# A change to a kernel

A Trainium2 kernel in raw Bass. Each change is traced through the code before it is run; then its result is given, and at the end why.

## The inputs

From the reference program:

~~~python
D_MODEL = 1024
BATCH = 1
SEQ = 256
DEPTH = 2
GRID_W = 64
CTX_LEN = 256
N_MIXERS = 4
Q_BLOCK = 128
ROPE_BASE = 10000.0
EPS = 1e-6
ADA_CHUNKS = 6
RET_HEADS = 4
RET_DK = D_MODEL // RET_HEADS
RET_DV = 2 * RET_DK
RET_CHUNK = 128
DIFF_HEADS = 8
DIFF_DH = D_MODEL // (2 * DIFF_HEADS)
DIFF_DV = 2 * DIFF_DH
NA_HEADS = 16
NA_DH = D_MODEL // NA_HEADS
NA_WIN_H = 8
NA_WIN_W = 16
MLA_HEADS = 16
MLA_Q_RANK = 256
MLA_KV_RANK = 128
MLA_NOPE = 64
MLA_ROPE = 32
MLA_V = 64
MLA_QK = MLA_NOPE + MLA_ROPE
FFN_HIDDEN = -(-8 * D_MODEL // (3 * 256)) * 256
N_MIXERS_2 = 2
D_FF = 4 * D_MODEL
CONV_WIDTH = 31
CONV_DIM = D_MODEL
MLSTM_INNER = 2 * D_MODEL
MLSTM_HEADS = 4
MLSTM_HEAD_DIM = MLSTM_INNER // MLSTM_HEADS
QKV_CONV_WIDTH = 5
CHUNK = 128
N_A = (DEPTH + 1) // 2
N_B = DEPTH // 2
ALPHA = (2 * DEPTH) ** 0.25
BETA = (8 * DEPTH) ** -0.25
LN_EPS = 1e-5
_drawn_inputs = setup_inputs
def setup_inputs(seed=0):
    out = dict(first_inputs(seed))
    for name, value in second_inputs(seed + 1).items():
        if name != "x":
            out[name + "_2"] = value
    return out
def setup_inputs(seed=0):
    import zlib
    import numpy as np
    out = dict(_drawn_inputs(seed))
    spreads = {}
    factors = {'ret_norm_g': 8.0,
     'diff_q_norm_g': 8.0,
     'diff_k_norm_g': 8.0,
     'diff_lambda': 8.0,
     'diff_subln_g': 24.052,
     'ada_b_2': 2.995,
     'conv_b_pw1_2': 8.0,
     'conv_b_dw_2': 8.0,
     'conv_ln_g_2': 35.719,
     'conv_ln_b_2': 41.824,
     'conv_b_pw2_2': 22.635,
     'ml_b_conv_2': 8.0,
     'ml_b_o_2': 26.115,
     'ml_gn_g_2': 28.546,
     'ml_skip_2': 28.586}
    for name, (base, spread) in spreads.items():
        noise = np.random.default_rng([zlib.crc32(name.encode()), seed]).standard_normal(out[name].shape)
        drawn = base * np.exp(spread * noise) if base else spread * noise
        out[name] = __import__('jax').numpy.asarray(drawn.astype(out[name].dtype))
    for name, factor in factors.items():
        out[name] = (out[name] * factor).astype(out[name].dtype)
    return out
~~~

## The kernel

This version passes the check below. Parts that the changes do not touch are left out, as marked.

~~~python
import math
from contextlib import ExitStack
import numpy as np
import concourse.bass as bass
from concourse import mybir
P = 128
D = 1024
LAT = 256
CTX = 256
TOK = LAT + CTX
DC = D // P
GRID_W = 64
RET_HEADS, RET_DK, RET_DV = 4, 256, 512
DIFF_HEADS, DIFF_DH, DIFF_DV = 8, 64, 128
# ... lines 15 to 24 left out
CONV_IN = CONV_ROWS * ROW_PADDED + CTX + 2 * CONV_PAD
CONV_OUT = CONV_IN - 2 * CONV_PAD
CONV_CTX = CONV_ROWS * ROW_PADDED
ML_INNER, ML_HEADS, ML_DH, ML_TAPS = 2048, 4, 512, 5
MLC = ML_INNER // P
ML_IN = LAT + CTX + 2 * (ML_TAPS - 1)
# ... lines 31 to 42 left out
FIRST = {}
# ... lines 44 to 60 left out
SLOTS = 4
LOOKAHEAD = SLOTS - 1
ADA_FIRST = 16
ADA_VECTOR = 11
# ... lines 65 to 75 left out
def program(nc, weights, ada, c_rows_d, x_t, ctx2_t, vecs_d, consts_d, ret_rope_d, ret_decay_d, diff_tab_d, lam_d,
# ... lines 77 to 84 left out
    with ctx:
# ... lines 86 to 88 left out
        K = 1024
# ... lines 90 to 92 left out
        X = at("x_res", [P, DC, TOK], 48 * K)
        H_AT, ARENA, TMP_AT, CONST_AT = 64 * K, 96 * K, 192 * K, 202 * K
        HHI = at("h_hi", [P, DC, TOK], H_AT, F32R)
        HLO = at("h_lo", [P, DC, TOK], H_AT + 16 * K, F32R)
        TMP = at("tmp", [P, 2560], TMP_AT)
# ... lines 98 to 171 left out
        ROWS = at("ml_rows", [36, 16, 512], ARENA + 32 * K)
        MPTS = [[at("ml_p_f0", [P, 4, LAT], TMP_AT), at("ml_p_b0", [P, 4, LAT], TMP_AT + 4 * K)],
                [at("ml_p_f1", [P, 4, LAT], ARENA + 56 * K), at("ml_p_b1", [P, 4, LAT], ARENA + 60 * K)]]
        def MPT(h, d):
            return MPTS[h % 2][d][:, :, :]
# ... lines 177 to 180 left out
        COLS_AT = 4 * 512
        M_COLS, M_TRI = TMP[:, COLS_AT:COLS_AT + 48], TMP[:, COLS_AT + 256:COLS_AT + 512]
# ... lines 183 to 192 left out
        o_by_head = o_spill.rearrange("p t (d h n) -> p t d h n", d=2, h=ML_HEADS)
        PS = [ctx.enter_context(nc.psum_tensor(f"bank{i}", [P, 512], F32)) for i in range(8)]
        sems = {}
        def S(name):
            if name not in sems:
                sems[name] = ctx.enter_context(nc.semaphore(name))
            return sems[name]
# ... lines 200 to 206 left out
        STREAMS = ((0, slice(0, LAT)), (1, slice(LAT, TOK)))
# ... lines 208 to 241 left out
        def _(sp):
# ... lines 243 to 259 left out
            def load_phase(ph, n_ada=0, g0=0, area=None, goes_on=False, at_tile=0):
                n0 = FIRST[ph] + SLOTS + LOOKAHEAD + at_tile
# ... lines 262 to 265 left out
                def step(t, s, with_ada):
                    slot = (n0 + s) % SLOTS
                    sp.wait_ge(S("w_lo_done"), t + (n0 + 1 - SLOTS))
                    sp.dma_start(RAW[:, slot, :], weights[t + n0]).then_inc(raw_full[slot], 16)
# ... lines 270 to 288 left out
            sp.dma_start(x_spill, X[:, :, :]).then_inc(S("stored"), 16)
# ... lines 290 to 297 left out
            sp.dma_start(X[:, :, :], x_spill).then_inc(S("x_back"), 16)
# ... lines 299 to 315 left out
            sp.dma_start(out_d, X[:, :, 0:LAT]).then_inc(S("stored"), 16)
            sp.wait_ge(S("stored"), 48)
        @block.gpsimd
        def _(pool):
            pool.dma_start(VECS[:, :], vecs_d).then_inc(S("vecs_in"), 16)
            pool.dma_start(X[:, :, :], x_t).then_inc(S("x_in"), 16)
# ... lines 322 to 358 left out
            pool.dma_start(X[:, :, LAT:TOK], ctx2_t).then_inc(S("x_in"), 16)
# ... lines 360 to 382 left out
            pool.dma_start(X[:, 0:3, LAT:TOK], w_gate_d).then_inc(S("ml_tables_in"), 16)
# ... lines 384 to 396 left out
            pool.dma_start(ROWS[0:36, 10, :], sel_d).then_inc(S("v_back"), 16)
            pool.wait_ge(S("rows_done"), 1)
            pool.dma_start(tmp(4)[:, 256:512], consts_d[2:4].rearrange("a p n -> p a n")).then_inc(S("tri_in"), 16)
            pool.wait_ge(S("rb_copy"), 8)
            for g in range(2):
                pool.wait_ge(S(f"o_spilled{g}"), 32)
            for h in range(ML_HEADS):
# ... lines 404 to 407 left out
            pool.wait_ge(S("ml_scores_done"), ML_HEADS)
# ... lines 409 to 416 left out
        def _(pe):
# ... lines 418 to 474 left out
                        last = split_mm(PS[o][:, 0:T], w(slot, o * P, P), (hi[:, k, 0:T], lo[:, k, 0:T]),
                                        k == 0, k == n - 1)
                        if k == n - 1 and o < DC - 1:
                            last.then_inc(S("bank_done"), 1)
                    last.then_inc(S("tile_done"), 1)
            def gemm_tokens(ph, group, n_k, hi, lo, n_t, bank0, first_wait):
                g0 = FIRST[ph] + group * n_k
                for k in range(n_k):
                    slot = (g0 + k) % SLOTS
                    pe.wait_ge(S("w_lo_done"), g0 + k + 1)
                    for t in range(n_t):
                        tok = slice(t * P, (t + 1) * P)
                        for half in range(2):
                            if k == 0:
                                first_wait(2 * t + half)
                            last = split_mm(PS[bank0 + 2 * t + half][:, :], (hi[:, k, tok], lo[:, k, tok]),
                                            w(slot, half * 512, 512), k == 0, k == n_k - 1)
                            if k == n_k - 1 and (t, half) != (n_t - 1, 1):
                                last.then_inc(S("bank_done"), 1)
                    last.then_inc(S("tile_done"), 1)
            def square_sums(q, T, bank):
                for c in range(DC):
                    pe.wait_ge(S("sq_done"), q * DC + c + 1)
                    mm(PS[bank][:, 0:T], ONES[:, :], tmp(3 + c % 2, T), start=c == 0, stop=c == DC - 1)\
                        .then_inc(S("sq_used"), 1)
            def feature_sums(z, T, ready, ready_base, bank):
                for c in range(DC):
                    pe.wait_ge(S(ready), ready_base + c + 1)
                    last = mm(PS[bank][:, 0:T], ONES[:, :], z[:, c, 0:T], start=c == 0, stop=c == DC - 1)
                last.then_inc(S("ln_sum_done"), 1)
            pe.wait_ge(S("consts_in"), 48)
            square_sums(0, TOK, 0)
            pe.wait_ge(S("silu_c_done"), 1)
            for n in range(ADA_VECTOR, ADA_FIRST):
                pe.wait_ge(S(f"ada_first{n // 4}"), 16 * 4)
                col = 2 * (n - ADA_VECTOR)
                for k in range(DC):
                    last = mm(PS[7][:, col:col + 2], ADA_RAW[:, n, k * P:(k + 1) * P], vec("c_cols", 2 * k, 2),
                              start=k == 0, stop=k == DC - 1)
            last.then_inc(S("ada_pe_done"), 1)
            pe.wait_ge(S("var_done"), 1)
            gemm_rows("ret_qk", TOK, 0, ["qk_free"], 16)
            for grp in range(2):
                def rv_free(b, grp=grp):
                    if grp == 0:
                        pe.wait_ge(S("qk_free"), 8 + 8 + b + 1)
                    elif b == 0:
                        pe.wait_ge(S("v_free"), 8)
                gemm_tokens("ret_v", grp, 8, HHI, HLO, 4, 0, rv_free)
            pe.wait_ge(S("v_free"), 16)
# ... lines 525 to 531 stand in the diff
                    for j in range(2):
                        for d in range(2):
                            last = mm(PS[b][:, j * LAT:(j + 1) * LAT],
# ... lines 535 to 540 stand in the diff
                        pe.wait_ge(S("on_done"), 4 * (h - 1) + t + 1)
                    i0 = (t % 2) * P
                    keys = ((0, 0), (1, 1), (2, 2), (3, 3)) if t < 2 else ((4, 2), (5, 3))
                    for n, (a, v) in enumerate(keys):
                        last = mm(PS[3 + t][:, :], ATT[:, a, i0:i0 + P], RV[:, v, 512 * h:512 * (h + 1)],
                                  start=n == 0, stop=n == len(keys) - 1)
# ... lines 547 to 552 stand in the diff
                        pe.wait_ge(S("ret_y_done"), 4 * h + t)
                    for f in range(4):
                        last = nc.tensor.transpose(PS[7][:, f * P:(f + 1) * P], ON[:, t % 2, f * P:(f + 1) * P],
                                                   IDENT[:, :])
                    last.then_inc(S("on_t_done"), 1)
            pe.wait_ge(S("ret_y_done"), 16)
            gemm_cols("ret_out", TOK, YHI, YLO, "ret_y_lo_done", 0)
            def ffn(layer, T, q, m, xbase, in_free):
                pe.wait_ge(S("x_upd"), xbase - DC + 1)
                square_sums(q, T, 0)
                pe.wait_ge(S("var_done"), q + 1)
                gemm_rows(f"ffn{layer}_in", T, m, in_free)
                for name in in_free:
                    pe.wait_ge(S(name), 4 + 22)
                fhi, flo = (FHI, FLO) if layer == 0 else (FHI1, FLO1)
                gemm_cols(f"ffn{layer}_out", T, fhi, flo, "f_lo_done", FFN_C * layer)
            ffn(0, TOK, 1, 1, 8, ["ffn0_a_free", "ffn0_g_free"])
            pe.wait_ge(S("x_upd"), 16 - DC + 1)
            square_sums(2, TOK, 0)
            pe.wait_ge(S("var_done"), 3)
            g0 = FIRST["diff_qk"]
            for t in range(16 + 3):
                if t == 0:
                    for a in range(LOOKAHEAD):
                        pe.wait_ge(S("w_lo_done"), g0 + a + 1)
                    for k in range(DC):
                        pe.wait_ge(S("h_lo_done"), 2 * DC + k + 1)
                        for a in range(LOOKAHEAD):
                            last = split_mm(PS[a][:, :], w((g0 + a) % SLOTS, k * P, P), (HHI[:, k, :], HLO[:, k, :]),
                                            k == 0, k == DC - 1)
                            if k == DC - 1:
                                last.then_inc(S("tile_done"), 1)
                elif LOOKAHEAD <= t < 16:
                    T = TOK if t < 8 else LAT
                    slot = (g0 + t) % SLOTS
                    pe.wait_ge(S("w_lo_done"), g0 + t + 1)
                    if t >= 4:
                        pe.wait_ge(S("dqk_raw"), t - 3)
                    for k in range(DC):
                        last = split_mm(PS[t % 4][:, 0:T], w(slot, k * P, P), (HHI[:, k, 0:T], HLO[:, k, 0:T]),
                                        k == 0, k == DC - 1)
                    last.then_inc(S("tile_done"), 1)
                u = t - 1
                if u == 0:
                    pe.wait_ge(S("diff_tab_in"), 32)
                if 0 <= u < 16:
                    T = TOK if u < 8 else LAT
                    pe.wait_ge(S("dqk_sq"), u + 1)
                    if u >= 2:
# ... lines 602 to 621 left out
            for u in range(16 + 3):
                if u < 16:
# ... lines 624 to 626 left out
                    for m in range(2):
                        part = slice(64 * m, 64 * (m + 1))
                        mm(PS[2 * (u % 2) + m][:, :], DQ[part, h, t * P:(t + 1) * P], DK[part, h, :],
# ... lines 630 to 662 left out
            def conv_taps(t):
# ... lines 664 to 668 left out
                for out0, rows, in0, pitch, n in ((0, CONV_ROWS, 0, ROW_PADDED, GRID_W), (LAT, 1, CONV_CTX, CTX, CTX)):
# ... lines 670 to 681 left out
            def mlp(j, T, q, m, xbase):
                feature_sums(X, T, "x_upd", xbase, 0)
# ... lines 684 to 690 left out
                feature_sums(X, T, "x_upd", xbase + 16, 0)
# ... lines 692 to 705 left out
            def gate_part(part, f):
                return X[:, part, LAT + 16 * f:LAT + 16 * f + 16]
# ... lines 708 to 731 left out
                    pe.wait_ge(S("w_lo_done"), g0 + k + 1)
                    pe.wait_ge(S("xc_lo_done"), k + 1)
                    for o in range(DC):
                        last = split_mm(PS[o][:, :], w(slot, o * P, P), (XMHI[:, k, :], XMLO[:, k, :]),
                                        k == 0, k == MLC - 1)
                        if k == MLC - 1 and o < DC - 1:
                            last.then_inc(S("bank_done"), 1)
                    last.then_inc(S("tile_done"), 1)
                pe.wait_ge(S(kdone), 8 * (grp + 1))
            for grp in range(2):
                gemm_inner("ml_q", grp, 0, "q_done")
                for c in range(DC):
                    wg = gate_part(0, 8 * grp + c)
                    mm(PS[0][0:16, 0:LAT], wg, MQ[:, 8 * grp + c, :], start=c == 0, stop=c == DC - 1)\
                        .then_inc(S("gate_mm"), 1)
                for c in range(DC):
                    wg = gate_part(0, 8 * grp + c)
                    mm(PS[0][0:16, LAT:TOK], wg, MQC[:, c, :], start=c == 0, stop=c == DC - 1)\
                        .then_inc(S("gate_mm"), 1)
                pe.wait_ge(S("gate_acc"), 2 + grp)
            for grp in range(2):
                gemm_inner("ml_k", grp, 0, "k_done")
                for c in range(DC):
                    mm(PS[0][0:16, :], gate_part(1, 8 * grp + c), MK[:, 8 * grp + c, :], start=c == 0, stop=c == DC - 1)\
                        .then_inc(S("gate_mm"), 1)
                pe.wait_ge(S("gate_acc"), 4 + grp)
            def ml_scores(h):
                if h >= 2:
                    pe.wait_ge(S("ml_p"), 4 * (h - 1))
                for j in range(4):
                    for d in range(4):
                        last = mm(PS[2 * (h % 2) + j // 2][:, (j % 2) * LAT:(j % 2 + 1) * LAT],
                                  MK[:, 4 * h + d, j * P:(j + 1) * P], MQ[:, 4 * h + d, :],
                                  start=d == 0, stop=d == 3)
                last.then_inc(S("ml_scores_done"), 1)
            for g in range(2):
                mm(PS[4 + g][0:36, :], vec("gate_sel", 36 * g, 36)[0:16, :], tmp(4)[0:16, :], start=True, stop=True)\
                    .then_inc(S("gate_rows"), 1)
            for h in range(2):
                ml_scores(h)
            pe.wait_ge(S("rows_done"), 1)
            for d in range(2):
                part = slice(32 * d, 32 * d + 4)
                for j in range(6):
                    if d:
                        row = ROWS[part, 12 if j < 4 else 14, (j % 4) * P:(j % 4 + 1) * P]
                    else:
                        a = (CTX if j < 2 or j >= 4 else 0) + (j % 2) * P
                        row = ROWS[part, 5 if j < 4 else 6, a:a + P]
                    last = mm(PS[4 + 3 * d][:, (d * 6 + j) * 4:(d * 6 + j) * 4 + 4], row, IDENT[part, part],
# ... lines 782 to 792 stand in the diff
                       start=True, stop=True).then_inc(S("rb_mm"), 1)
            pe.wait_ge(S("rb_copy"), 8)
            pe.wait_ge(S("ml_cols_copy"), 1)
            for h in range(ML_HEADS):
                parts = [(d, t, [j for j in range(4) if j >= 2 or (j <= t if d == 0 else j >= t)])
                         for d in range(2) for t in range(2)]
                pe.wait_ge(S("ml_p"), 4 * h + 4)
                if h >= 2:
                    pe.wait_ge(S("ml_h_done"), 4 * (h - 1))
                for n, (d, t, keys) in enumerate(parts):
                    for i, j in enumerate(keys):
                        last = mm(PS[4 + h % 2][:, n:n + 1], MPT(h, d)[:, j, t * P:(t + 1) * P], ONES[:, 0:1],
                                  start=i == 0, stop=i == len(keys) - 1)
                last.then_inc(S("ml_den"), 1)
                for n, (d, t, keys) in enumerate(parts):
                    m = 4 * h + n
                    if m >= 2:
                        pe.wait_ge(S("ml_h_done"), m - 1)
                    for i, j in enumerate(keys):
                        last = mm(PS[6 + n % 2][:, :], MPT(h, d)[:, j, t * P:(t + 1) * P],
                                  MV2[:, j, 512 * h:512 * (h + 1)], start=i == 0, stop=i == len(keys) - 1)
                    last.then_inc(S("ml_num"), 1)
                if h + 2 < ML_HEADS:
                    ml_scores(h + 2)
            pe.wait_ge(S("hn_done"), 8)
            for f in range(MLC):
                if f >= 4:
                    pe.wait_ge(S("ml_y_done"), f - 3)
                for t in range(2):
                    last = nc.tensor.transpose(PS[f % 4][:, t * P:(t + 1) * P], MH[:, t, f * P:(f + 1) * P],
                                               IDENT[:, :])
                last.then_inc(S("hn_tr"), 1)
            pe.wait_ge(S("ml_y_done"), 16)
            gemm_cols("down", LAT, MYHI, MYLO, "ml_y_lo", 0)
            mlp(1, LAT, 7, 7, 32 + 8 + 16)
        @block.scalar
        def _(act):
            def f(out, in_, func, **kw):
                return nc.scalar.activation(out, in_, func, **kw)
            own = Chain(act, S("act_own"))
            def hi(n, slot, first=False):
                act.wait_ge(raw_full[slot], raw_full_value(n, slot))
                if not first:
                    act.wait_ge(S("tile_done"), n - LOOKAHEAD)
                f(WHI[:, slot, :], RAW[:, slot, :], ACT.Copy).then_inc(S("w_hi_done"), 1)
            def hi_ahead(ph, t, s):
                n0 = FIRST[ph] + LOOKAHEAD
                hi(t + n0, (n0 + s) % SLOTS, first=isinstance(t, int) and t + n0 < SLOTS)
            def weights_only(ph):
                tiles(act, COUNT[ph], SLOTS, lambda t, i, s: hi_ahead(ph, t, s))
# ... lines 843 to 851 left out
            def h_hi(m, T):
                for c in range(DC):
                    act.wait_ge(S("raw_done"), m * DC + c + 1)
                    f(HHI[:, c, 0:T], hbuf(c, T), ACT.Copy).then_inc(S("h_hi_done"), 1)
            def log_sigmoid(q, a, e, u, l):
                act.wait_ge(S("ls_abs"), q + 1)
                f(e, a, ACT.Exp, scale=-1.0).then_inc(S("ls_exp"), 1)
# ... lines 859 to 865 left out
            for c in range(DC):
                if c >= 2:
                    act.wait_ge(S("sq_used"), c - 1)
                f(tmp(3 + c % 2), X[:, c, :], ACT.Square).then_inc(S("sq_done"), 1)
# ... lines 870 to 878 left out
            for grp in range(2):
                for k in range(8):
                    hi_ahead("ret_v", 8 * grp + k, 8 * grp + k)
                for b in range(1, 8, 2):
                    bank_ready(act, "ret_v", b, grp)
                    f(RV[:, b // 2, 1024 * grp + 512:1024 * grp + 1024], PS[b][:, :], ACT.Copy)\
# ... lines 885 to 893 left out
            for h in range(RET_HEADS):
                if h:
                    act.wait_ge(S("decay_used"), h)
                for n, (table, col) in enumerate(((0, h), (1, 4 + h), (4, h), (5, 4 + h))):
                    last = f(tmp(n), DECAY_E[:, table, :], ACT.Exp, scale=LG[:, col:col + 1])
# ... lines 899 to 910 left out
            for c in range(16):
                f(YHI[:, c, :], RG[:, c, :], ACT.Copy).then_inc(S("ret_y_hi_done"), 1)
            weights_only("ret_out")
            def ffn(layer, T, q, m, x0):
                squares(q, T, X, "x_upd", x0)
# ... lines 916 to 918 left out
                def tile(t, i, s):
# ... lines 920 to 925 left out
                    else:
                        act.wait_ge(S(f"ffn{layer}_g_free"), p + 5)
                        f(fhi[:, p, 0:T], tmp(s // 2 % 2, T), ACT.Copy).then_inc(S("f_hi_done"), 1)
# ... lines 929 to 931 left out
            squares(2, TOK, X, "x_upd", 8)
            h_hi(2, TOK)
            for t in range(16 + 3):
                if t < 16:
# ... lines 936 to 943 left out
                    f(DRAWB[:, t % 4, 0:T], PS[t % 4][:, 0:T], ACT.Copy).then_inc(S("dqk_raw"), 1)
# ... lines 945 to 951 left out
            for b in range(1, 8, 2):
                bank_ready(act, "diff_v", b)
                f(DV[:, b // 2, 512:1024], PS[b][:, :], ACT.Copy).then_inc(S("v_free"), 1)
            act.wait_ge(S("lam_dot"), 1)
            f(DCOL[:, 2:4], DCOL[:, 2:4], ACT.Exp).then_inc(S("lam_exp"), 1)
            scale = DIFF_DH ** -0.5
            for u in range(16 + 2):
                if u < 16:
                    for m in range(2):
                        col = 4 + 2 * (u % 2) + m
# ... lines 962 to 964 left out
                        f(DE[:, u % 2, m, :], PS[2 * (u % 2) + m][:, :], ACT.Exp, scale=scale,
                          bias=DCOL[:, col:col + 1], accum_out=DCOL[:, col + 4:col + 5]).then_inc(S("d_exp"), 1)
                a = u - 2
                if 0 <= a < 16:
# ... lines 969 to 971 left out
                    f(DPT[:, a % 2, :], PS[4 + a % 2][:, :], ACT.Copy).then_inc(S("d_pt"), 1)
# ... lines 973 to 982 left out
            for h in range(DIFF_HEADS):
                act.wait_ge(S("do_norm"), h + 1)
                f(DOHI[:, h, :], DO[:, h, :], ACT.Copy).then_inc(S("do_hi_done"), 1)
# ... lines 986 to 988 left out
            def conv_z(p):
# ... lines 990 to 994 left out
                f(CZ[:, p, LAT:TOK], acc[:, CONV_CTX:CONV_CTX + CTX], ACT.Identity, bias=vec("b_dw", p))\
                    .then_inc(S("conv_z_done"), 1)
            def conv_diag(p):
                if p >= 2:
                    act.wait_ge(S("conv_pe_done"), p - 1)
                for j in range(PE_TAPS):
                    last = f(CDIAG[:, p % 2, j, :], IDENT[:, :], ACT.Copy, scale=vec("w_dw", p * CONV_W + DVE_TAPS + j))
                last.then_inc(S("conv_diag_done"), 1)
            conv_diag(0)
            for t in range(16):
# ... lines 1005 to 1011 left out
                else:
                    act.wait_ge(S("pw1_a_free"), 4 + p + 1)
                    for j in range(POOL_TAPS):
# ... lines 1015 to 1019 left out
                        f(CTAP[:, n % TAP_RING, :], CIN[:, p, tap:tap + CONV_OUT], ACT.Copy,
# ... lines 1021 to 1027 left out
            for c in range(DC):
# ... lines 1029 to 1032 left out
                f(HHI[:, c, :], tmp(c % 2), ACT.Copy).then_inc(S("cz_hi_done"), 1)
            weights_only("pw2")
            def mlp(j, T, q, m, ln):
                squares(q, T, X, "z_centered", ln * DC)
# ... lines 1037 to 1048 left out
                squares(q + 1, T, X, "z_centered", (ln + 1) * DC)
            mlp(0, TOK, 5, 5, 1)
            h_hi(6, TOK)
            def up_x(t, i, s):
                hi_ahead("up_x", t, s)
                act.wait_ge(S("tile_done"), t + (FIRST["up_x"] + 1))
                f(XMHI[:, t, :], PS[s][:, :], ACT.Copy).then_inc(S("up_hi_done"), 1)
# ... lines 1056 to 1061 left out
            for grp in range(2):
                for k in range(16):
                    hi_ahead("ml_v", 16 * grp + k, 16 * grp + k)
                for b in range(1, 8, 2):
                    bank_ready(act, "ml_v", b, grp)
                    f(MV[:, b // 2, 1024 * grp + 512:1024 * grp + 1024], PS[b][:, :], ACT.Copy)\
                        .then_inc(S("v_done"), 1)
            for c in range(MLC):
                act.wait_ge(S("vt_tr"), c + 1)
                if c >= 2:
                    act.wait_ge(S("gate_mm"), c - 1)
                f(tmp(c % 2), PS[1 + c % 2][:, :], ACT.Copy).then_inc(S("vt_done"), 1)
            def x_conv(k):
                act.wait_ge(S("mconv_done"), k + 1)
                f(XC[:, k, 0:LAT], M_ACC[:, 0:LAT], ACT.Silu, bias=vec("ml_b_conv", k))
                f(XC[:, k, LAT:TOK], M_ACC[:, ML_CTX:ML_CTX + CTX], ACT.Silu, bias=vec("ml_b_conv", k))\
                    .then_inc(S("xc_done"), 1)
            act.wait_ge(S("v_spilled"), 16)
            for g in range(4):
                for k in range(16):
                    t = 16 * g + k
                    hi_ahead("ml_o", t, t)
                    if t % 4 == 3:
                        x_conv(t // 4)
                for n in range(4):
                    t, half = n // 2, n % 2
                    o = MOG[:, g % 2, t, half * 512:(half + 1) * 512]
                    act.wait_ge(S("o_add"), 4 * g + n + 1)
                    f(o, o, ACT.Sigmoid).then_inc(S("o_done"), 1)
            act.wait_ge(S("tile_done"), FIRST["ml_q"])
            for k in range(-2, 32):
                if k >= 0:
                    hi_ahead("ml_q", k, k)
                if k + 2 < MLC:
                    f(XMHI[:, k + 2, :], XC[:, k + 2, :], ACT.Copy).then_inc(S("xc_hi_done"), 1)
                if k >= 0 and k % MLC == MLC - 1:
                    grp = k // MLC
                    if grp:
                        act.wait_ge(S("gate_mm"), 32)
                    else:
                        for g in range(2):
                            act.wait_ge(S(f"o_spilled{g}"), 32)
                    for o in range(1, DC, 2):
                        bank_ready(act, "ml_q", o, grp)
                        f(MQ[:, 8 * grp + o, :], PS[o][:, 0:LAT], ACT.Copy)
                        f(MQC[:, o, :], PS[o][:, LAT:TOK], ACT.Copy).then_inc(S("q_done"), 1)
            for grp in range(2):
                for k in range(MLC):
                    hi_ahead("ml_k", MLC * grp + k, MLC * grp + k)
                for o in range(1, DC, 2):
# ... lines 1112 to 1129 stand in the diff
            for h in range(ML_HEADS):
                z = MH[:, 0, 512 * h:512 * (h + 1)]
                f(z, z, ACT.Identity, scale=GN_RSTD[:, h:h + 1], bias=GN_NMR[:, h:h + 1]).then_inc(S("hn_done"), 1)
            for c in range(MLC):
                act.wait_ge(S("ml_y_raw"), c + 1)
                f(MYHI[:, c, :], tmp(c % 4, LAT), ACT.Copy).then_inc(S("ml_y_hi"), 1)
            weights_only("down")
            mlp(1, LAT, 7, 7, 3)
        @block.vector
        def _(dve):
            V = nc.vector
            own = Chain(dve, S("dve_own"))
            def lo(n, slot):
                dve.wait_ge(S("w_hi_done"), n + 1)
                V.tensor_tensor(WLO[:, slot, :], RAW[:, slot, :], WHI[:, slot, :].bitcast(F32), SUB)\
                    .then_inc(S("w_lo_done"), 1)
            def lo_ahead(ph, t, s):
                n0 = FIRST[ph] + LOOKAHEAD
                lo(t + n0, (n0 + s) % SLOTS)
            def ada_product(a, tile, area):
                junk, _, rows = area
                for st in range(2):
                    ins = V.scalar_tensor_tensor(junk[:, :] if st == 0 else tile, tile, 1.0, rows[:, st, :], MUL, MUL,
                                                 accum_out=MOD[:, bass.ds(a * 2 + st, 1)])
                return ins
            def ada_tile(t, i, s, body, g0, area):
                dve.wait_ge(ada_full[s % 2], i * (8 * body) + 16 * ((g0 + s) // 2 + 1))
                if g0 or not isinstance(t, int) or t:
                    dve.wait_ge(S("ada_used"), t + g0)
                ada_product(t + (g0 + ADA_FIRST), area[1][:, s % 2, :], area).then_inc(S("ada_used"), 1)
            def ada_finish(a0, a1):
                for st in range(2):
                    own(V.tensor_tensor(MOD[:, 2 * a0 + st:2 * a1:2], MOD[:, 2 * a0 + st:2 * a1:2],
                                        vec("ada_b", a0, a1 - a0), ADD))
                for a in range(a0, a1, DC):
                    if a // DC % 6 in (1, 4):
                        own(V.tensor_scalar(MOD[:, 2 * a:2 * (a + DC)], MOD[:, 2 * a:2 * (a + DC)], 1.0, None, ADD))
            def rows_back(n):
                dve.wait_ge(S("c_rows_back"), 16 * n)
            def weights_only(ph, n_ada=0, g0=0, area=None):
                def both(t, i, s):
                    lo_ahead(ph, t, s)
                    ada_tile(t, i, s, SLOTS, g0, area)
                tiles(dve, n_ada, SLOTS, both)
                tiles(dve, COUNT[ph] - n_ada, SLOTS, lambda t, i, s: lo_ahead(ph, t + n_ada, s + n_ada))
            def variance(q, T, bank, eps):
                dve.wait_ge(S("sq_used"), DC * (q + 1))
                V.tensor_scalar(tmp(2, T), PS[bank][:, 0:T], 1.0 / D, eps, MUL, ADD).then_inc(S("var_done"), 1)
                dve.wait_ge(S("std_done"), q + 1)
                own(V.reciprocal(tmp(2, T), tmp(2, T)))
            def modulate(m, T, scale, shift, normed=True):
                for c in range(-1, DC):
# ... lines 1182 to 1184 left out
                    if normed and n < DC:
                        V.tensor_tensor(hbuf(n, T), X[:, n, 0:T], tmp(2, T), MUL).then_inc(S("dve_own"), 1)
# ... lines 1187 to 1189 left out
                    src = X[:, c, :]
# ... lines 1191 to 1198 left out
            def residual(ph, T, layer, gate, x0):
                for o in range(DC):
                    bank_ready(dve, ph, o)
                    for st, cols in streams(T):
                        last = V.scalar_tensor_tensor(X[:, o, cols], PS[o][:, cols], mod(layer, gate, o, st),
                                                      X[:, o, cols], MUL, ADD)
# ... lines 1205 to 1271 left out
            for h in range(RET_HEADS):
# ... lines 1273 to 1388 left out
            own(V.reduce_sum(DCOL[:, 2:3], DLAM[:, 0:64], AX.X))
            V.reduce_sum(DCOL[:, 3:4], DLAM[:, 128:192], AX.X).then_inc(S("lam_dot"), 1)
# ... lines 1391 to 1395 left out
            for u in range(16 + 3):
                if u < 16:
                    if u >= 2:
                        dve.wait_ge(S("d_exp"), 2 * (u - 1))
                    for m in range(2):
                        col = 4 + 2 * (u % 2) + m
                        dve.wait_ge(S("d_score"), 2 * u + m + 1)
                        own(V.reduce_max(DCOL[:, col + 12:col + 13], PS[2 * (u % 2) + m][:, :], AX.X))
                        V.tensor_scalar(DCOL[:, col:col + 1], DCOL[:, col + 12:col + 13], -scale, None, MUL)\
# ... lines 1405 to 1441 left out
            def conv_sum(p):
# ... lines 1443 to 1448 left out
                V.tensor_tensor(acc0[:, CONV_CTX:CONV_CTX + CTX], acc0[:, CONV_CTX:CONV_CTX + CTX],
                                PS[2 * p % 8][:, LAT:TOK], ADD).then_inc(S("conv_acc_done"), 1)
            for t in range(16):
# ... lines 1452 to 1461 left out
                V.scalar_tensor_tensor(CIN[:, p, CONV_CTX + CONV_PAD:CONV_CTX + CONV_PAD + CTX], ps[:, LAT:TOK],
# ... lines 1463 to 1490 left out
            for c in range(DC):
                for st, cols in STREAMS:
                    g = mod(2, 2, c, st)
                    own(V.tensor_tensor(FUSE[:, 0:1], vec("b_pw2", c), g, MUL))
                    last = V.tensor_scalar(X[:, c, cols], X[:, c, cols], ALPHA, FUSE[:, 0:1], MUL, ADD)
# ... lines 1496 to 1498 left out
            def norm_x(ln, q, T, g, b, j):
                layer_norm(ln, q, T, X)
                for c in range(DC):
                    last = V.tensor_tensor(X[:, c, 0:T], X[:, c, 0:T], tmp(2, T), MUL)
                own(last)
                for c in range(DC):
                    V.tensor_scalar(X[:, c, 0:T], X[:, c, 0:T], vec(g, 8 * j + c), vec(b, 8 * j + c), MUL, ADD)\
                        .then_inc(S("x_final"), 1)
            def norm_modulate(ln, q, m, T, g, b, j, layer, first, keep):
# ... lines 1508 to 1518 left out
                layer_norm(ln, q, T, X)
                modulate(m, T, lambda c, st: f_gain[:, 2 * c + st:2 * c + st + 1],
                         lambda c, st: f_bias[:, 2 * c + st:2 * c + st + 1])
                for c in range(DC):
                    last = V.tensor_tensor(X[:, c, 0:keep], X[:, c, 0:keep], tmp(2, keep), MUL)
                own(last)
                for c in range(DC):
                    last = V.tensor_scalar(X[:, c, 0:keep], X[:, c, 0:keep], a_gain[:, c:c + 1], a_bias[:, c:c + 1],
# ... lines 1527 to 1584 left out
            def conv_chunk(k):
                for dst, cols in ((2, slice(0, LAT)), (ML_CTX + 2, slice(LAT, TOK))):
# ... lines 1587 to 1612 left out
            for grp in range(2):
                for k in range(-2 if grp == 0 else 0, MLC):
                    if k >= 0:
                        lo_ahead("ml_q", MLC * grp + k, MLC * grp + k)
                    if grp == 0 and k + 2 < MLC:
                        dve.wait_ge(S("xc_hi_done"), k + 3)
                        V.tensor_tensor(XMLO[:, k + 2, :], XC[:, k + 2, :], XMHI[:, k + 2, :].bitcast(F32), SUB)\
                            .then_inc(S("xc_lo_done"), 1)
                if grp == 0:
                    for g in range(2):
                        dve.wait_ge(S(f"o_spilled{g}"), 32)
                else:
                    dve.wait_ge(S("gate_mm"), 32)
                for o in range(0, DC, 2):
                    bank_ready(dve, "ml_q", o, grp)
                    V.tensor_copy(MQ[:, 8 * grp + o, :], PS[o][:, 0:LAT])
                    V.tensor_copy(MQC[:, o, :], PS[o][:, LAT:TOK]).then_inc(S("q_done"), 1)
                gate_add(1 + grp, 16 + 16 * (grp + 1))
                if grp == 0:
                    for k in range(MLC):
                        last = V.tensor_scalar(XCL[:, k, :], XC[:, k, 0:LAT], vec("skip", k), None, MUL)
                    own(last)
            for grp in range(2):
                for k in range(MLC):
                    lo_ahead("ml_k", MLC * grp + k, MLC * grp + k)
                for o in range(0, DC, 2):
                    bank_ready(dve, "ml_k", o, grp)
                    V.tensor_copy(MK[:, 8 * grp + o, :], PS[o][:, :]).then_inc(S("k_done"), 1)
                gate_add(3 + grp, 48 + 8 * (grp + 1))
            def R(i):
                return ROWS[0:36, i, :]
            BACK = slice(32, 36)
            dve.wait_ge(S("gate_rows"), 2)
            own(V.memset(R(11), 0.0))
            for g, dst in ((0, R(0)), (1, R(2))):
                V.tensor_copy(dst[:, 0:CTX], PS[4 + g][0:36, LAT:TOK])
                own(V.tensor_copy(dst[:, CTX:TOK], PS[4 + g][0:36, 0:LAT]))
                own(V.tensor_copy(dst[BACK, :], PS[4 + g][BACK, ::-1]))
            log_sigmoid(1, R(2), R(4), R(5), R(6), R(7), R(8), R(4))
            own(V.tensor_tensor_scan(R(8), R(4), R(11), 0.0, ADD, ADD))
            own(V.tensor_tensor(R(5), R(0), R(8), SUB))
            own(V.tensor_tensor_scan(R(9), R(5), R(5), 0.0, MAX, MAX))
            own(V.tensor_tensor(R(6), R(8), R(9), ADD))
            V.tensor_scalar(R(6), R(6), -1.0, None, MUL)
            own(V.tensor_scalar(R(9), R(9), -1.0, None, MUL))
            V.tensor_copy(ROWS[BACK, 12, :], ROWS[BACK, 5, ::-1])
            V.tensor_copy(ROWS[BACK, 14, 0:LAT], ROWS[BACK, 6, ::-1][:, 0:LAT])
            V.tensor_copy(ROWS[BACK, 14, LAT:TOK], ROWS[BACK, 9, ::-1][:, 0:LAT]).then_inc(S("rows_done"), 1)
            dve.wait_ge(S("ml_cols"), 2)
# ... lines 1662 to 1677 stand in the diff
                for d in range(2):
                    dve.wait_ge(S("ml_exp"), 2 * h + d + 1)
                    for t in range(2):
                        diag = MPT(h, d)[:, t, t * P:(t + 1) * P]
                        last = V.tensor_tensor(diag, diag, M_TRI[:, d * P:(d + 1) * P], MUL)
                    own(last)
                    dve.wait_ge(S("ml_scores_done"), h + 1)
                    for b in range(2):
                        p_b = MPT(h, d)[:, 2 * b:2 * b + 2, :].rearrange("p a n -> p (a n)")
                        V.scalar_tensor_tensor(p_b, PS[2 * (h % 2) + b][:, :], ML_DH ** -0.5, p_b, MUL, MUL)\
                            .then_inc(S("ml_p"), 1)
            def ml_out(h):
                den = PS[4 + h % 2][:, 0:4]
                exp_m = M_COLS.rearrange("p (d j h) -> p d j h", d=2, j=6)[:, :, 4:6, h]
                dve.wait_ge(S("ml_den"), h + 1)
                own(V.tensor_scalar(M_NEG, den, -1.0, None, MUL))
                own(V.tensor_tensor(M_DEN, den, M_NEG, MAX))
                own(V.tensor_tensor(M_DEN.rearrange("p (d t) -> p d t", d=2), M_DEN.rearrange("p (d t) -> p d t", d=2),
                                    exp_m, MAX))
                own(V.reciprocal(M_DEN, M_DEN))
                dve.wait_ge(S("o_back"), 16 * (h + 1))
                for d in range(2):
                    for t in range(2):
                        n = 2 * d + t
                        dst = MH[:, t, 512 * h:512 * (h + 1)] if d == 0 else MO2[:, t, 1, :]
                        dve.wait_ge(S("ml_num"), 4 * h + n + 1)
                        V.scalar_tensor_tensor(dst, PS[6 + n % 2][:, :], M_DEN[:, n:n + 1], MO2[:, t, d, :], MUL, MUL)\
                            .then_inc(S("ml_h_done"), 1)
                dve.wait_ge(S("ml_h_done"), 4 * h + 4)
                for t in range(2):
                    hs = MH[:, t, 512 * h:512 * (h + 1)]
                    V.tensor_tensor(hs, hs, MO2[:, t, 1, :], ADD).then_inc(S("head_done"), 1)
                for t in range(2):
                    r = t * ML_HEADS + h
                    dve.wait_ge(S("head_done"), 2 * h + t + 1)
                    last = V.bn_stats(GN_STATS[:, 6 * r:6 * r + 6], MH[:, t, 512 * h:512 * (h + 1)])
                own(last)
                for t in range(2):
                    r = t * ML_HEADS + h
# ... lines 1717 to 1723 stand in the diff
                    ml_out(h - 1)
                    if h + 1 < ML_HEADS:
                        ml_args(h + 1)
            ml_out(ML_HEADS - 1)
            V.tensor_scalar(GN_VAR, GN_AGGR[:, 1:16:2], LN_EPS, None, ADD).then_inc(S("ret_var"), 1)
            dve.wait_ge(S("ret_std"), 17)
            own(V.reciprocal(GN_RSTD, GN_VAR))
            V.scalar_tensor_tensor(GN_NMR, GN_AGGR[:, 0:16:2], -1.0, GN_RSTD, MUL, MUL).then_inc(S("ret_nmr"), 1)
            dve.wait_ge(S("ret_nmr"), 17)
            for h in range(ML_HEADS):
                z, r = MH[:, 1, 512 * h:512 * (h + 1)], ML_HEADS + h
                V.tensor_scalar(z, z, GN_RSTD[:, r:r + 1], GN_NMR[:, r:r + 1], MUL, ADD).then_inc(S("hn_done"), 1)
            dve.wait_ge(S("z_back"), 16)
            for c in range(MLC):
                y = tmp(c % 4, LAT)
                if c >= 4:
                    dve.wait_ge(S("ml_y_lo"), c - 3)
                dve.wait_ge(S("hn_tr"), c + 1)
                V.scalar_tensor_tensor(y, PS[c % 4][:, 0:LAT], vec("gn_g", c), XCL[:, c, :], MUL, ADD)\
                    .then_inc(S("ml_y_done"), 1)
                dve.wait_ge(S("ml_y_done"), c + 1)
                V.tensor_tensor(y, y, MZ2[:, c, :], MUL).then_inc(S("ml_y_raw"), 1)
            weights_only("down")
            residual("down", LAT, 3, 2, 56)
            mlp(1, LAT, 7, 7, 3, 64)
def _rope_angles(quarter):
    inv = np.power(np.float32(10000.0), -np.arange(quarter, dtype=np.float32) / np.float32(quarter))
    pos = np.arange(LAT)
    row = (pos // GRID_W).astype(np.float32)
    col = (pos % GRID_W).astype(np.float32)
    return row[None, :] * inv[:, None], col[None, :] * inv[:, None]
def _constants():
    f32 = np.float32
    p = np.arange(P)
    ident = np.eye(P, dtype=f32)
    ones = np.ones((P, P), f32)
    tri_f = (p[None, :] >= p[:, None]).astype(f32)
    tri_b = (p[None, :] <= p[:, None]).astype(f32)
    consts = np.stack([ident, ones, tri_f, tri_b])
    ret_rope = np.zeros((P, 2, 2, LAT), f32)
    for par, ang in enumerate(_rope_angles(RET_DK // 4)):
        ret_rope[:, 0, par] = np.cos(np.concatenate([ang, ang]))
        ret_rope[:, 1, par] = np.sin(np.concatenate([ang, -ang]))
    j = (np.arange(2) * P)[None, :, None] + p[:, None, None]
    i = np.arange(LAT)[None, None, :]
    ret_decay = np.stack([np.maximum(i - j, 0), np.maximum(j - i, 0), i >= j, i <= j,
                          CTX + i - j, LAT - i + j], axis=1).astype(f32).reshape(P, 6, 512)
    row, col = _rope_angles(DIFF_DH // 4)
    ang = np.concatenate([row, row, col, col] * 2)
# ... lines 1773 to 1780 left out
    sel = np.zeros((36, ML_HEADS * P), f32)
    for d in range(2):
        sel[32 * d:32 * d + ML_HEADS] = np.repeat(np.eye(ML_HEADS, dtype=f32), P, axis=1)
# ... lines 1784 to 1794 left out
def kernel(**inputs):
# ... lines 1796 to 1828 left out
    for h in range(ML_HEADS):
# ... lines 1830 to 1875 left out
~~~

## The check

Each version is built for the chip and then run in the instruction-level simulator with its race detector on. The run must end, and the outputs must be finite and agree with the reference within bounds. A version can fail by a data race, a semaphore race, a deadlock, NaN or inf, wrong values, a read of memory that it has not written, or a refusal by the build. The simulator fills memory that was never written with NaN and refuses most reads of bytes that still belong to an earlier tile. The race detector takes semaphore waits and drains, with what follows from them, as order. Queue order serves between TensorE's matmuls and transposes, except in the row-tile case below; on another engine it does not order a compute instruction's write after an earlier compute instruction's read, whatever the distance. It also counts as data races, when nothing orders them, two engines on one PSUM bank and 32-partition quadrant, reads included; two matmuls from different row tiles of one tiling mode into one bank and quadrant; and two Pool instructions in which different Q7 cores both read or both write the same 16 partitions, the cores being counted from each operand's start partition. A wait on an engine's compute instruction covers its earlier compute instructions. Most reads of SBUF or PSUM bytes last written under another tensor's name are refused, padding included.

## Change 1, to the kernel above

~~~diff
--- before.py
+++ after.py
@@ -525,7 +525,7 @@
             gemm_rows("ret_g", TOK, 0, ["rg_free"])
             pe.wait_ge(S("rg_free"), 8 + 16)
             pe.wait_ge(S("qk_rope_done"), 16)
-            for h in range(RET_HEADS):
+            def ret_scores(h):
                 if h:
                     pe.wait_ge(S("att_done"), 3 * h)
                 for b, (key0, q0) in enumerate(((0, 0), (LAT, 0), (LAT, LAT))):
@@ -535,6 +535,8 @@
                                       QK[:, 8 + 2 * h + d, key0 + j * P:key0 + (j + 1) * P],
                                       QK[:, 2 * h + d, q0:q0 + LAT], start=d == 0, stop=d == 1)
                     last.then_inc(S("score_done"), 1)
+            ret_scores(0)
+            for h in range(RET_HEADS):
                 def ret_values(t):
                     pe.wait_ge(S("att_done"), 3 * h + (2 if t < 2 else 3))
                     if h:
@@ -547,6 +549,8 @@
                     last.then_inc(S("ret_o_done"), 1)
                 for t in range(4):
                     ret_values(t)
+                if h + 1 < RET_HEADS:
+                    ret_scores(h + 1)
                 for t in range(4):
                     pe.wait_ge(S("on_done"), 4 * h + t + 1)
                     if h or t:
@@ -782,11 +786,11 @@
                               start=True, stop=True)
                 last.then_inc(S("ml_cols"), 1)
             pe.wait_ge(S("v_back"), 32)
-            for d in range(2):
-                part = slice(32 * d, 32 * d + 4)
-                row = ROWS[part, 14, LAT:2 * LAT] if d else ROWS[part, 9, CTX:TOK]
-                for h in range(ML_HEADS):
-                    n = d * 4 + h
+            for h in range(ML_HEADS):
+                for d in range(2):
+                    part = slice(32 * d, 32 * d + 4)
+                    row = ROWS[part, 14, LAT:2 * LAT] if d else ROWS[part, 9, CTX:TOK]
+                    n = 2 * h + d
                     if n >= 2:
                         pe.wait_ge(S("rb_copy"), n - 1)
                     mm(PS[5 + n % 2][:, 0:LAT], ROWS[part, 10, h * P:(h + 1) * P], row,
@@ -1112,18 +1116,26 @@
                     bank_ready(act, "ml_k", o, grp)
                     f(MK[:, 8 * grp + o, :], PS[o][:, :], ACT.Copy).then_inc(S("k_done"), 1)
             log_sigmoid(1, ROWS[0:36, 4, :], ROWS[0:36, 5, :], ROWS[0:36, 6, :], ROWS[0:36, 7, :])
-            for n in range(8):
-                act.wait_ge(S("rb_mm"), n + 1)
-                f(X[:, n, LAT:TOK], PS[5 + n % 2][:, 0:LAT], ACT.Copy).then_inc(S("rb_copy"), 1)
+            def rb_copies(n0, n1):
+                for n in range(n0, n1):
+                    act.wait_ge(S("rb_mm"), n + 1)
+                    f(X[:, n, LAT:TOK], PS[5 + n % 2][:, 0:LAT], ACT.Copy).then_inc(S("rb_copy"), 1)
+            def ml_exps(h, d):
+                act.wait_ge(S("ml_arg"), 2 * h + d + 1)
+                f(MPT(h, d), MPT(h, d), ACT.Exp).then_inc(S("ml_exp"), 1)
+            rb_copies(0, 4)
+            ml_exps(0, 0)
+            rb_copies(4, 6)
+            ml_exps(0, 1)
+            rb_copies(6, 8)
             act.wait_ge(S("ml_cols_copy"), 1)
             for d in range(2):
                 a = (d * 6 + 4) * 4
                 last = f(M_COLS[:, a:a + 8], M_COLS[:, a:a + 8], ACT.Exp)
             last.then_inc(S("exp_m_done"), 1)
-            for h in range(ML_HEADS):
+            for h in range(1, ML_HEADS):
                 for d in range(2):
-                    act.wait_ge(S("ml_arg"), 2 * h + d + 1)
-                    f(MPT(h, d), MPT(h, d), ACT.Exp).then_inc(S("ml_exp"), 1)
+                    ml_exps(h, d)
             act.wait_ge(S("ret_var"), 17)
             f(GN_VAR, GN_VAR, ACT.Sqrt).then_inc(S("ret_std"), 1)
             act.wait_ge(S("ret_nmr"), 17)
@@ -1662,16 +1674,14 @@
             V.tensor_copy(M_COLS[:, 0:24], PS[4][:, 0:24])
             V.tensor_copy(M_COLS[:, 24:48], PS[7][:, 24:48]).then_inc(S("ml_cols_copy"), 1)
             dve.wait_ge(S("ml_cols_copy"), 1)
-            dve.wait_ge(S("exp_m_done"), 1)
-            dve.wait_ge(S("rb_copy"), 8)
-            dve.wait_ge(S("tri_in"), 16)
             def ml_args(h):
                 if h >= 2:
                     dve.wait_ge(S("ml_num"), 4 * (h - 1))
                 for d in range(2):
+                    dve.wait_ge(S("rb_copy"), 2 * h + d + 1)
                     for j in range(4):
                         col = (d * 6 + j) * 4 + h
-                        last = V.tensor_scalar(MPT(h, d)[:, j, :], X[:, d * 4 + h, LAT:TOK], M_COLS[:, col:col + 1],
+                        last = V.tensor_scalar(MPT(h, d)[:, j, :], X[:, 2 * h + d, LAT:TOK], M_COLS[:, col:col + 1],
                                                0.0, ADD, MIN)
                     last.then_inc(S("ml_arg"), 1)
             def ml_probs(h):
@@ -1717,7 +1727,9 @@
                     last = V.bn_aggr(GN_AGGR[:, 2 * r:2 * r + 2], GN_STATS[:, 6 * r:6 * r + 6])
                 own(last)
             ml_args(0)
+            dve.wait_ge(S("tri_in"), 16)
             ml_args(1)
+            dve.wait_ge(S("exp_m_done"), 1)
             for h in range(ML_HEADS):
                 ml_probs(h)
                 if h:
~~~

### Trace

1. The hunks in order.
 - PE, retention: the score block becomes `ret_scores(h)` (QK into three score banks, `score_done`, `att_done`). Head 0 is issued before the loop, and head h+1 after the values of h and before its transposes.
 - PE, mLSTM: the row-broadcast loop becomes h outer, d inner, with `n = 2 * h + d`. It reads ROWS 9, 10 and 14 and writes PS[5] and PS[6].
 - ACT: the eight `rb_copy` copies are split 0-3, 4-5, 6-7, with `ml_exps(0, 0)` and `ml_exps(0, 1)` between them.
 - DVE: the waits on `exp_m_done` 1, `rb_copy` 8 and `tri_in` 16 leave the top. `ml_args` now waits for `rb_copy` at `2 * h + d + 1` and reads `X[:, 2 * h + d, LAT:TOK]`.
 - DVE: `tri_in` is waited for between `ml_args(0)` and `ml_args(1)`, and `exp_m_done` after `ml_args(1)`.

2. Retention: do early scores overwrite banks or ATT still in use? `ret_scores(1)` waits for `att_done` 3, which `ret_values(2)` and `ret_values(3)` of head 0 already needed. So the consumer has passed all three score groups of head 0. ATT for head 1 can only be formed after `score_done` passes 3. Those score matmuls follow head 0's values on the PE queue, and matmuls complete in program order by the Trainium skill's TensorE page. A wait on the new score therefore covers the ATT reads.

3. Do the transposes still guard their buffers? Each waits for `on_done` 4h+t+1, and for `ret_y_done` 4h+t before PS[7] is reused. `ret_values(t)` of the next head still waits for `on_done` 4(h-1)+t+1 before writing PS[3+t]. The last trip, h=3, skips the call because `h + 1 < RET_HEADS` fails. The ACT lines that write ON are left out, so whether they relied on the old place of the scores cannot be read. Nothing printed fails there.

4. Broadcast banks: does the new order put two row tiles in one bank? d=0 uses partitions 0-3 and even n, hence PS[5]. d=1 uses partitions 32-35 and odd n, hence PS[6]. Each bank has one row tile in this loop. Reuse at n=2 waits for `rb_copy` 1, at n=7 for `rb_copy` 6, so the copy of n-2 is done. Earlier readers of PS[5] finished before `rows_done`, which PE waited for.

5. X indices: the copy of n writes `X[:, n, LAT:TOK]`, and n=2h+d matches the new read `X[:, 2 * h + d, LAT:TOK]`. For h=0, d=1 the wait is 2, for h=3, d=1 it is 8. ACT increments in order, so each threshold covers its row. The values reach the right head and direction.

6. Can the interleaving stop? ACT copies 0-3, then needs `ml_arg` 1. DVE gives that after `ml_cols_copy` and `rb_copy` 1. `ml_cols` precedes the broadcasts on PE, so DVE reaches `ml_args(0)`. Then ACT copies 4-5, needs `ml_arg` 2 (DVE needs `rb_copy` 2), copies 6-7 and does the exps of M_COLS. DVE's later wait for `exp_m_done` follows `ml_args(1)`, which needs only `rb_copy` 4. No cycle.

7. M_COLS while `exp_m_done` is not yet met: `ml_args` reads columns `(d * 6 + j) * 4 + h` with j<4, that is 0-15 and 24-39. ACT's Exp rewrites 16-23 and 40-47. They are disjoint. M_TRI is read only in `ml_probs`, after both waits. `ml_p_f0` and `ml_p_b0` cover TMP bytes 0-8K, M_COLS starts at float 2048, which is 8K. No overlap for head 0.

8. What did the removed `rb_copy` 8 also guard? Head 1's buffers lie elsewhere: `ml_p_f1` at `ARENA + 56 * K` and `ml_p_b1` at `ARENA + 60 * K`, each 4*256*4 = 4 KiB per partition. `ROWS` is `[36, 16, 512]` at `ARENA + 32 * K`: 2 KiB per row index, 32 KiB in all, so it ends at ARENA+64K. Index 12 starts at ARENA+56K, index 14 at ARENA+60K. So `ml_p_f1` covers rows 12-13 and `ml_p_b1` covers rows 14-15, on all 128 partitions.

9. Who still reads those rows? Row 12 and the first half of row 14 go to the `ml_cols` matmuls, and DVE has waited for `ml_cols` 2. Row 14 is also the moving operand of the broadcasts for d=1: `ROWS[part, 14, LAT:2 * LAT]`, partitions 32-35, columns 256-511, bytes ARENA+61K to 62K. That is exactly j=1 of `ml_p_b1`. The reads are n=1, 3, 5 and 7.

10. `ml_args(1)`, d=0: it waits for `rb_copy` 3 and writes rows 12-13, which no broadcast reads (they use 9, 10 and 14). Closed.

11. `ml_args(1)`, d=1: it waits for `rb_copy` 4, so only matmuls n=0..3 are known finished. Matmul 5 starts after `rb_copy` 4 and matmul 7 after `rb_copy` 6, and both read row 14. Does any other wait of DVE cover them? `ml_cols`, `ml_cols_copy` and `tri_in` do not: the tri DMA is issued after `rows_done` alone. `if h >= 2` skips `ml_num` for head 1. `exp_m_done`, which follows all eight copies, now comes after `ml_args(1)`. So DVE's write of `MPT(1, 1)[:, 1, :]` and PE's read for n=5 and n=7 have no order in either direction: PE's waits are on ACT copies, which `ml_arg` 3 and 4 do not follow.

12. Would timing hide it? ACT may well finish copies 4-5 while DVE works on `ml_args(0)` and `ml_args(1)` d=0, so the read may come first and give right values. That is no semaphore order between two engines. In the other order the read would meet bytes last written under `ml_p_b1`, a refused read, but that needs one particular schedule.

13. Weighing: retention, banks, indices, tables and progress close on the printed lines. The unordered pair of step 11 exists on every schedule: a PE read of ROWS row 14 against a DVE write of `ml_p_b1` on partitions 32-35. The race detector should report it. The refused read ranks below, as it depends on timing. The forecast is a data race.

Verdict before the run: it fails with a data race (chance of passing: 4 in 100).

### Result

The version failed with a data race.

~~~text
RaceCondition: Single-core race (core 0)
READ(ml_rows_132) without proper synchronization with prior op WRITE(ml_p_b1_136) which is DVE instruction #2303, but this READ is only synchronized with DVE instructions through #2287.
Prior Instruction I-26969 : DVE TensorScalarPtr out=[dt.float32@ml_p_b1_136_set+256:[[1024, 128], [1, 256]]] in=[dt.float32@x_res_52_set+1792:[[4096, 128], [1, 256]], dt.float32@tmp_55_set+2077:[[2560, 128], [1, 1]], 0] op0=AluOpType.add reverse0=False op1=AluOpType.min reverse1=False apply_transpose=False is_tensor_scalar_addr=False is_scalar_tensor_tensor=False is_tensor_tensor_scan=False negate_second_output=False 
Current Instruction I-15515 :  PE Matmult wait:S[rb_copy]>=4 out=[dt.float32@bank6_set:[[512, 128], [1, 256]]] in=[dt.float32@ml_rows_132_set+269568:[[8192, 4], [1, 256]], dt.float32@ml_rows_132_set+267520:[[8192, 4], [1, 128]]] start_tensor_calc=True stop_tensor_calc=True tile_size=(32, 128) tile_position=(32, 0)  update:S[rb_mm]++1
~~~

## Trying a fix

Step 11 found it. The PE matmul waiting for `rb_copy` 4 is n=5 (269568 = 32*8192 + 14*512 + 256); DVE #2303 is j=1 of `MPT(1, 1)`. That one pass needs `rb_copy` 8, which also covers n=7. Step 10 clears `MPT(1, 0)`.

~~~diff
--- before.py
+++ after.py
@@ -1679,5 +1679,5 @@
                     dve.wait_ge(S("ml_num"), 4 * (h - 1))
                 for d in range(2):
-                    dve.wait_ge(S("rb_copy"), 2 * h + d + 1)
+                    dve.wait_ge(S("rb_copy"), 8 if (h, d) == (1, 1) else 2 * h + d + 1)
                     for j in range(4):
                         col = (d * 6 + j) * 4 + h
~~~

Copy n=7 follows matmul 7 through `rb_mm` 8, so `rb_copy` 8 orders every row 14 read before the write of `ml_p_b1`. No cycle arises: ACT reaches copies 6 and 7 once it has `ml_arg` 2, which `ml_args(0)` supplies. Head 0 still starts early. The remaining risk is a second fault in left-out lines; ON and the TMP readers look ordered, so a pass is likely. Chance of passing: 92 in 100.

The patched version passed the check.

The run confirms that `rb_copy` 8 before the writes of `MPT(1, 1)` cures the fault; the patched version was not run on a chip. It gives up the overlap of that pass with copies 4 to 7 and with the exponentials of head 0 that ACT issues among the copies. `MPT(1, 0)` still starts at `rb_copy` 3. The forecast's remark that ON and the TMP readers look ordered rests partly on left-out lines, and no run tested the retention hunks alone.

## Why change 1 failed

Before the change, `dve.wait_ge(S("rb_copy"), 8)` ahead of `ml_args` kept each broadcast read ahead of each argument write, the aliased row included. The rule comes from the checker's statement and the Trainium skill's overview page: engines run independently and only semaphores order them. The result on a chip could be wrong too: a write landing first would put decay arguments into the row broadcast for the backward direction of heads 2 or 3 (not run).

The trace in hindsight. The forecast was right, by the real cause. Steps 8 to 11 decided it. The conclusion of step 11 holds, but its last clause is turned round: `ml_arg` 4 does follow `rb_copy` 4, the wait of matmul n=5; what leaves the pair open is that the copies PE waits on do not follow `ml_arg` 3 or 4. Step 12 left the order of the two accesses open; the message settles it for this run, listing the DVE write as prior. Steps 2 and 3 rested on left-out lines, the DVE lines that form ATT and the ACT lines that write ON; the patched version, which keeps the retention reorder, settles that for the check only.

To carry over. When a wait for all items is split into per-item waits, list every buffer written after it and check aliases by byte address: the old wait may also have protected later items' source rows lying under the destination.
